# A change to a kernel

A Trainium2 kernel in Tile. Each change is traced through the code before it is run; then its result is given, and at the end why.

## The inputs

From the reference program:

~~~python
D_MODEL = 1024
BATCH = 1
SEQ = 1024
DEPTH = 1
HEAD_DIM = 64
ATTN_HEADS_PER_GROUP = 8
DILATED_GROUPS = ((128, 1), (512, 4), (2048, 16))
N_GROUPS = 3
ATTN_WIDTH = ATTN_HEADS_PER_GROUP * HEAD_DIM
N_ATTN_HEADS = N_GROUPS * ATTN_HEADS_PER_GROUP
QBLOCK = 128
N_BUCKETS = 32
MAX_DISTANCE = 2048
RWKV_HEADS = 8
RWKV_HEAD_SIZE = 64
RWKV_WIDTH = RWKV_HEADS * RWKV_HEAD_SIZE
DECAY_LORA = 64
AAA_LORA = 64
GN_EPS = 64e-5
RMS_EPS = 1e-6
QKV_COLS = 3 * N_GROUPS * ATTN_WIDTH
OFF_ATTN_GATE = QKV_COLS
OFF_RWKV = OFF_ATTN_GATE + ATTN_WIDTH
RWKV_SHIFT_COLS = 3 * RWKV_WIDTH + DECAY_LORA + AAA_LORA
OFF_RWKV_GATE = OFF_RWKV + RWKV_SHIFT_COLS
OFF_MERGE = OFF_RWKV_GATE + RWKV_WIDTH
IN_COLS = OFF_MERGE + 2 * D_MODEL
kernel_name = "hybrid_dilated_attn_rwkv7_gated_merge"
_drawn_inputs = setup_inputs
def setup_inputs(seed: int = 0) -> dict:
    key = jax.random.key(seed)
    ks = jax.random.split(key, 20)
    f32 = jnp.float32
    nrm = lambda k, shape: jax.random.normal(k, shape, f32)
    L = DEPTH
    return {
        "x": nrm(ks[0], (BATCH, SEQ, D_MODEL)),
        "pre_norm_gain": 1.0 + 0.05 * nrm(ks[1], (L, D_MODEL)),
        "w_in": nrm(ks[2], (L, D_MODEL, IN_COLS)) * D_MODEL ** -0.5,
        "rel_bias": 0.5 * nrm(ks[3], (N_BUCKETS, N_ATTN_HEADS)),
        "rwkv_shift_mix": jax.random.uniform(ks[4], (L, RWKV_SHIFT_COLS), f32),
        "rwkv_w0": jax.random.uniform(ks[5], (L, RWKV_WIDTH), f32, -6.0, 1.0),
        "rwkv_w_up": nrm(ks[6], (L, DECAY_LORA, RWKV_WIDTH)) * 0.5 * DECAY_LORA ** -0.5,
        "rwkv_a0": 0.5 * nrm(ks[7], (L, RWKV_WIDTH)),
        "rwkv_a_up": nrm(ks[8], (L, AAA_LORA, RWKV_WIDTH)) * 0.5 * AAA_LORA ** -0.5,
        "rwkv_k_k": 0.85 + 0.05 * nrm(ks[9], (L, RWKV_WIDTH)),
        "rwkv_k_a": 1.0 + 0.05 * nrm(ks[10], (L, RWKV_WIDTH)),
        "rwkv_r_k": 0.1 * nrm(ks[11], (L, RWKV_HEADS, RWKV_HEAD_SIZE)),
        "rwkv_ln_w": 1.0 + 0.05 * nrm(ks[12], (L, RWKV_WIDTH)),
        "rwkv_ln_b": 0.01 * nrm(ks[13], (L, RWKV_WIDTH)),
        "w_up_attn": nrm(ks[14], (L, ATTN_WIDTH, D_MODEL)) * ATTN_WIDTH ** -0.5,
        "w_up_rwkv": nrm(ks[15], (L, RWKV_WIDTH, D_MODEL)) * RWKV_WIDTH ** -0.5,
        "w_out": nrm(ks[16], (L, D_MODEL, D_MODEL)) * D_MODEL ** -0.5,
        "post_norm_gain": 1.0 + 0.05 * nrm(ks[17], (L, D_MODEL)),
    }
def setup_inputs(seed=0):
    import zlib
    import numpy as np
    out = dict(_drawn_inputs(seed))
    spreads = {}
    factors = {'rwkv_w_up': 3.391, 'rwkv_ln_b': 8.0}
    for name, (base, spread) in spreads.items():
        noise = np.random.default_rng([zlib.crc32(name.encode()), seed]).standard_normal(out[name].shape)
        drawn = base * np.exp(spread * noise) if base else spread * noise
        out[name] = __import__('jax').numpy.asarray(drawn.astype(out[name].dtype))
    for name, factor in factors.items():
        out[name] = (out[name] * factor).astype(out[name].dtype)
    return out
~~~

## The kernel

This version passes the check below. Parts that the changes do not touch are left out, as marked.

~~~python
# ... lines 1 to 6 stand in the diff
from concourse.masks import make_identity
from concourse._compat import with_exitstack
F32 = mybir.dt.float32
F32R = mybir.dt.float32r
AF = mybir.ActivationFunctionType
ALU = mybir.AluOpType
PSUM = bass.MemoryType.PSUM
DRAM = bass.MemoryType.DRAM
P = 128
S = 1024
D = 1024
KT = 8
HD = 64
NH = 8
NPAIR = 4
AW = 512
RW = 512
# ... lines 24 to 28 left out
OFF_GB = 8320
RMS_EPS = 1e-6
GN_EPS = 64e-5
C = 64
NC_ALL = S // C
# ... lines 34 to 47 stand in the diff
GROUPS = ((128, 1), (512, 4), (2048, 16))
def attention_units():
    units, off = [], 0
    for n in range(8):
        w = 128 if n == 0 else 256
        units.append((0, n, 128 * n + 128 - w, w, off, 256 - w))
        off += w
    for n in range(8):
        w = 128 if n % 2 == 0 else 256
        units.append((1, n, 128 * n + 128 - w, w, off, 512 - w))
        off += w
    for n in range(8):
        units.append((2, n, 128 * n, 128, off, 512))
# ... lines 61 to 65 left out
def constant_tables():
    import numpy as np
    onehot = np.zeros((32, 3, 384), np.float32)
    fill = np.full((1, 3, 384), NEG, np.float32)
    for g, (window, dil) in enumerate(GROUPS):
        steps = window // dil if g < 2 else 63
        rel = np.arange(steps + 1)
# ... lines 73 to 77 left out
        fill[0, g, 255 - rel] = 0.0
    i, t = np.arange(P)[:, None], np.arange(P)[None, :]
    own, other = i // C == 0, t // C == 0
    src, dst = i % C, t % C
    gmask = np.zeros((P, 2, P), np.float32)
    for h in range(2):
        b, a = (~own, ~other) if h == 0 else (own, other)
        gmask[:, h] = np.where(a, src < dst, src <= dst) * np.where(b, -1.0, 1.0)
    t = np.arange(C)[None, :]
    lmask = ((src // 32 == t // 32) & (src % 32 >= 16) & (t % 32 < 16)).astype(np.float32)
    sel = np.zeros((2, 4, 4, 2, HD), np.float32)
    for h in range(2):
        for r in range(4):
            sel[h, r, r, h] = 1.0
    return dict(onehot=onehot.reshape(32, 1152), fill=fill.reshape(1, 1152), gmask=gmask.reshape(P, 2 * P), lmask=lmask,
                sel=sel.reshape(8, 512))
class Kernel:
# ... lines 95 to 101 stand in the diff
        for k0 in range(0, kt, 4):
            st = self.wst.tile([P, 4, P], F32, name="wstage", tag="wstage")
            nc.sync.dma_start(st, src[k0 * P:(k0 + 4) * P, col0:col0 + P].rearrange("(k p) c -> p k c", p=P))
            hi = self.whl.tile([P, 4, P], F32R, name="whi", tag="whi")
            lo = self.whl.tile([P, 4, P], F32R, name="wlo", tag="wlo")
            self.split(st, hi, lo)
            out += [(hi[:, k], lo[:, k]) for k in range(4)]
        return out
    def split(self, x, hi, lo):
        if self.hi_on_dve:
            self.nc.vector.tensor_copy(hi, x)
# ... lines 113 to 149 stand in the diff
    def gview(self, t, g, half):
        if g == 0:
            return self.nat(t, half)
        if g == 1:
            return t.rearrange("p (r i c) -> p c r i", r=4, c=4)[:, 2 * half:2 * half + 2]
# ... lines 155 to 161 left out
    def start(self):
# ... lines 163 to 170 left out
        self.hstack = ExitStack()
        self.hpool = self.hstack.enter_context(tc.tile_pool(name="hT", bufs=1, side="right"))
        self.w_in = a["w_in"][0]
        self.sstack = ExitStack()
        self.small = self.sstack.enter_context(tc.tile_pool(name="small", bufs=1))
        self.ident = cst.tile([P, P], F32, name="ident")
        make_identity(nc, self.ident)
# ... lines 178 to 181 left out
        self.gain = cst.tile([P, KT], F32, name="gain")
# ... lines 183 to 186 left out
        with tc.tile_pool(name="xin", bufs=1) as xin, tc.tile_pool(name="xps", bufs=4, space=PSUM) as xps:
            tiles = []
            def load(t):
# ... lines 190 to 192 left out
                tiles.append(x)
# ... lines 194 to 197 left out
            for half in range(2):
                hh = self.hpool.tile([P, KT, 512], F32R, name=f"hh{half}")
                hl = self.hpool.tile([P, KT, 512], F32R, name=f"hl{half}")
                self.hT.append((hh, hl))
                if half:
                    self.w_wa = self.load_split(self.w_in, KT, OFF_WA)
                xs = []
                for j in range(4):
# ... lines 206 to 208 left out
                    sq = xin.tile([P, D], F32, name="sq", tag="sq", bufs=2)
                    st = xin.tile([P, 2], F32, name="st", tag="st", bufs=4)
                    if half:
                        nc.vector.tensor_tensor_reduce(sq, x, x, 1.0, 0.0, ALU.mult, ALU.add, st[:, 0:1])
                    else:
                        nc.scalar.activation(sq, x, AF.Square, accum_out=st[:, 0:1])
                    nc.scalar.activation(st[:, 1:2], st[:, 0:1], AF.Sqrt, bias=self.eps[:, 0:1], scale=1.0 / D)
                    nc.vector.reciprocal(st[:, 0:1], st[:, 1:2])
                    xn = xin.tile([P, D], F32, name="xn", tag="xn", bufs=5)
                    nc.vector.tensor_scalar(xn, x, st[:, 0:1], None, ALU.mult)
                    xs.append(xn)
                for k in range(KT):
                    ps = xps.tile([P, 512], F32, name="xT", tag="xT")
                    for j in range(4):
                        nc.tensor.transpose(ps[:, j * P:(j + 1) * P], xs[j][:, k * P:(k + 1) * P], self.ident)
                    nc.scalar.activation(hh[:, k], ps, AF.Copy, scale=self.gain[:, k:k + 1])
                    nc.vector.scalar_tensor_tensor(hl[:, k], ps, self.gain[:, k:k + 1], hh[:, k].bitcast(F32),
                                                   ALU.mult, ALU.subtract)
    def small_loads(self):
# ... lines 228 to 230 left out
        def cols(name, n):
            t = vecs[:, used[0]:used[0] + n]
            used[0] += n
            if name is None:
# ... lines 235 to 240 left out
        self.mix = cols("rwkv_shift_mix", 13)
# ... lines 242 to 245 left out
        self.r_k = cols("rwkv_r_k", 4)
# ... lines 247 to 249 left out
        self.waup = self.small.tile([P, RW], F32, name="waup")
        nc.sync.dma_start(self.waup[0:64], a["rwkv_w_up"][0])
        nc.sync.dma_start(self.waup[64:128], a["rwkv_a_up"][0])
        self.gmask = self.small.tile([P, 2, 2 * C], F32, name="gmask")
        nc.sync.dma_start(self.gmask.rearrange("p h t -> p (h t)"), a["gmask"])
        self.lmask = self.small.tile([P, C], F32, name="lmask")
        nc.sync.dma_start(self.lmask, a["lmask"])
    def bias_table(self):
        nc, tc, a = self.nc, self.tc, self.a
        self.bias_d = [self.dram.tile([P, 384], F32, name=f"bias_d{n}") for n in range(24)]
        with tc.tile_pool(name="bs", bufs=1) as bs, tc.tile_pool(name="bps", bufs=2, space=PSUM) as bps:
# ... lines 261 to 265 left out
            nc.sync.dma_start(fl, bass.AP(tensor=a["fill"].tensor, offset=a["fill"].offset, ap=[[0, 24], [1, 1152]]))
# ... lines 267 to 274 left out
    def bias_rows(self, n):
        self.nc.sync.dma_start(self.bias_d[n], self.bias_r[n:n + 1].to_broadcast([P, 384]))
    def rwkv(self):
# ... lines 278 to 280 left out
        self.ga_d = self.dram.tile([KT, P, S], F32, name="ga_d")
        self.tb_d = self.dram.tile([KT, P, S], F32, name="tb_d")
        with ExitStack() as ctx:
            pool = lambda **k: ctx.enter_context(tc.tile_pool(**k))
            self.rc = rc = pool(name="rc", bufs=1)
            self.rw = pool(name="rw", bufs=1)
            self.ps_ch = pool(name="ps_ch", bufs=1, space=PSUM)
            self.ps_y = pool(name="ps_y", bufs=1, space=PSUM)
            self.ps_g = pool(name="ps_g", bufs=2, space=PSUM)
            self.ps_i = pool(name="ps_i", bufs=1, space=PSUM)
            self.sgn = rc.tile([P, 1], F32, name="sgn")
            nc.vector.memset(self.sgn[0:C], -1.0)
            nc.vector.memset(self.sgn[C:], 1.0)
            for t in (self.w0, self.a0, self.k_a):
                nc.vector.tensor_scalar(t, t, 0.5, None, ALU.mult)
            nc.vector.tensor_scalar(self.k_a1, self.k_a, -1.0, 1.0, ALU.mult, ALU.add)
            self.blk = rc.tile([P, P], F32, name="blk")
            nc.vector.memset(self.blk, 0.0)
            nc.vector.memset(self.blk[0:64, 0:64], 1.0)
            nc.vector.memset(self.blk[64:128, 64:128], 1.0)
            self.hs = rc.tile([P, NPAIR, 2 * NPAIR], F32, name="hs")
            nc.vector.memset(self.hs, 0.0)
            for p in range(NPAIR):
                for h in range(2):
                    nc.vector.memset(self.hs[h * 64:h * 64 + 64, p, 2 * p + h:2 * p + h + 1], 1.0)
            self.selp = rc.tile([2 * NPAIR, NPAIR, P], F32, name="selp")
            ps = self.ps_g.tile([P, NPAIR, SEG], F32, name="pg", tag="pg")
            for p in range(NPAIR):
                nc.tensor.transpose(ps[0:2 * NPAIR, p], self.hs[:, p], self.ident)
            nc.vector.tensor_copy(self.selp, ps[0:2 * NPAIR])
            self.mhalf = rc.tile([P, 1], F32, name="mhalf")
            nc.vector.memset(self.mhalf, -0.5)
            self.smask = rc.tile([P, NPAIR * SEG], F32, name="smask")
            nc.vector.memset(self.smask, 1.0)
            nc.vector.memset(self.smask.rearrange("p (c t) -> p c t", t=C)[:, :, 0:1], 0.0)
            self.gt, self.tt = [], []
            for i in range(3):
                self.gt.append(rc.tile([P, 2, NPAIR, CPS, 2 * C], F32, name=f"gt{i}"))
            for i in range(2):
                self.tt.append(rc.tile([P, NPAIR, CPS, C], F32, name=f"tt{i}"))
            self.x_d = [self.dram.tile([NH * CPS, C, C], F32, name=f"x_d{i}") for i in range(2)]
            blank = self.t_("kk").rearrange("p a t -> p (a t)")
            nc.vector.memset(blank, 0.0)
            for x_d in self.x_d:
                nc.sync.dma_start(x_d.rearrange("m (a s) t -> (m a) (s t)", a=P // (NH * CPS)), blank)
            self.st = self.rw.tile([P, NPAIR, HD], F32, name="state", tag="state", bufs=2)
            nc.vector.memset(self.st, 0.0)
            self.wa_d = self.dram.tile([P, S], F32, name="wa_d")
            raw = self.rw.tile([P, 1 + S], F32, name="waraw", tag="bk")
            wa = self.rw.tile([P, S], F32, name="wa0", tag="ar", bufs=3)
            nc.vector.memset(raw[:, 0:1], 0.0)
            self.proj(OFF_WA, lambda half, ps: nc.scalar.copy(self.nat(raw[:, 1:], half), self.pview(ps, 0)), self.w_wa)
            for t0 in range(0, S, 512):
                d = self.t_("q").rearrange("p a t -> p (a t)")
                nc.gpsimd.tensor_tensor(d, raw[:, t0:t0 + 512], raw[:, t0 + 1:t0 + 513], ALU.subtract)
                nc.vector.scalar_tensor_tensor(wa[:, t0:t0 + 512], d, self.mix[:, 12:13],
                                               raw[:, t0 + 1:t0 + 513], ALU.mult, ALU.add)
                nc.scalar.activation(wa[0:64, t0:t0 + 512], wa[0:64, t0:t0 + 512], AF.Tanh)
                nc.sync.dma_start(self.wa_d[:, t0:t0 + 512], wa[:, t0:t0 + 512])
            self.raw_d = self.dram.tile([3, NPAIR, P, 1 + S], F32, name="raw_d")
# ... lines 341 to 385 stand in the diff
        def evac(half, ps):
            t = self.ev.tile([P, 512], F32, name="tb", tag="zt")
            if g:
                nc.scalar.activation(t, ps, AF.Tanh, scale=0.5)
            else:
                nc.vector.tensor_copy(t, ps)
            nc.sync.dma_start((self.ga_d, self.tb_d)[g][d, :, half * 512:half * 512 + 512], t)
        return self.proj_steps((OFF_GA, OFF_GB)[g] + d * P, evac)
    def span_chunks(self, span):
        nc = self.nc
        def chunk(p, i):
            def evac(ps):
                t = self.ev.tile([P, HALF], F32, name="rv", tag="zt")
                nc.scalar.copy(t.rearrange("p (i r) -> p r i", r=16), ps.rearrange("p (r i) -> p r i", i=32))
# ... lines 400 to 421 stand in the diff
            def evac(half, ps):
                t = self.ev.tile([P, 512], F32, name="zt", tag="zt")
                nc.scalar.activation(t, ps, AF.Tanh, scale=0.5)
                nc.vector.scalar_tensor_tensor(t, t, 1.0, ps, ALU.add, ALU.mult)
                nc.sync.dma_start(self.szr_d[hp, :, half * 512:half * 512 + 512], t)
            return self.proj_steps(OFF_ZR + hp * P, evac)
# ... lines 428 to 454 stand in the diff
        v4 = lambda t: t.rearrange("p a (c t) -> p a c t", t=C)
        c, cm = self.t_("c"), self.t_("cm")
        nc.vector.tensor_scalar(sig, sig, 1.0, None, ALU.add)
        nc.vector.tensor_tensor_scan(flat(c), self.smask, flat(sig), 0.0, ALU.mult, ALU.add)
        nc.gpsimd.tensor_tensor(cm, c, sig, ALU.subtract)
        q = self.t_("q")
        kk = self.t_("kk")
# ... lines 462 to 481 stand in the diff
        nc.gpsimd.tensor_tensor(ar[:, :, :, C:], v4(r), v4(ew), ALU.mult)
        nc.vector.scalar_tensor_tensor(kk, aa, 1.0, kk, ALU.add, ALU.mult)
        nc.vector.scalar_tensor_tensor(bk[:, :, :, 0:C], v4(kk), 0.5, v4(ei), ALU.mult, ALU.mult)
        for p in pairs:
# ... lines 486 to 514 stand in the diff
        nm, nb = NH * CPS, C // 16
        tin_d, x_d = self.dram.tile([nm, C, C], F32, name=f"tin_d{s}"), self.x_d[s % 2]
        half = lambda d, h: d[h * nm // 2:(h + 1) * nm // 2].rearrange("m s t -> s m t")
        for h in range(2):
            nc.sync.dma_start(half(tin_d, h), gt[own[h], h, :, :, own[h]].rearrange("q p c t -> q (p c) t"))
        x = self.rw.tile([nb * nm, 16, 16], F32, name="xinv", tag="ys")
# ... lines 521 to 523 left out
        tm = self.rw.tile([nb * nm, 64], F32, name="xtmp", tag="xtmp", bufs=1)
        for j in range(1, 15):
            n = 15 - j
            o = tm[:, :j * n].rearrange("p (m n) -> p m n", n=n)
            nc.vector.tensor_tensor(o, x[:, 0:j, j:j + 1].to_broadcast([nb * nm, j, n]),
                                    x[:, j:j + 1, j + 1:].to_broadcast([nb * nm, j, n]), ALU.mult)
            nc.vector.tensor_tensor(x[:, 0:j, j + 1:], x[:, 0:j, j + 1:], o, ALU.add)
# ... lines 531 to 537 stand in the diff
        nm = NH * CPS
# ... lines 539 to 583 stand in the diff
        bkt = self.rw.tile([P, NPAIR, 2, CPS, HD], F32, name="bkt", tag="bkt", bufs=2)
        uv = self.rw.tile([P, NPAIR, 2, CPS, HD], F32, name="uv", tag="uv", bufs=2)
# ... lines 586 to 606 stand in the diff
        yt = self.rw.tile([P, NPAIR, 2, HD], F32, name="yt", tag="yt", bufs=YB)
# ... lines 608 to 614 stand in the diff
            nc.gpsimd.tensor_tensor(sw, st, wc[:, :, ch].to_broadcast([P, NPAIR, HD]), ALU.mult)
# ... lines 616 to 653 stand in the diff
        n = 2 * NPAIR
        d = self.t_("d")
        dh = d.rearrange("p a (h c) -> p (a h) c", h=2)
        sm = self.rw.tile([P, n], F32, name="sm", tag="sm", bufs=2)
        nc.vector.tensor_reduce(sm, yt, mybir.AxisListType.X, ALU.add)
        nc.vector.tensor_scalar(sm, sm, -1.0 / HD, None, ALU.mult)
        nc.vector.tensor_tensor(dh, yt, sm[:, :, None].to_broadcast([P, n, HD]), ALU.add)
        nc.scalar.activation(yt, dh, AF.Square)
        nc.vector.tensor_reduce(sm, yt, mybir.AxisListType.X, ALU.add)
# ... lines 663 to 677 stand in the diff
        self.split(src, hi, lo)
        return hi, lo
    def up(self, w, parts, d, evac):
        nc = self.nc
        w = self.load_split(w, NPAIR, d * P)
        for half in range(2):
            ps = self.acc.tile([P, 512], F32, name="acc", tag="acc")
            c = slice(half * 512, half * 512 + 512)
            for k, ((oh, ol), (hi, lo)) in enumerate(zip(parts, w)):
                nc.tensor.matmul(ps, hi, oh[:, c], start=k == 0, stop=False)
                nc.tensor.matmul(ps, hi, ol[:, c], start=False, stop=False)
                nc.tensor.matmul(ps, lo, oh[:, c], start=False, stop=k == NPAIR - 1)
            evac(half, ps)
    def attention(self):
# ... lines 692 to 695 left out
        with ExitStack() as ctx:
            pool = lambda **k: ctx.enter_context(tc.tile_pool(**k))
            self.at = at = pool(name="at", bufs=1, side="right")
            early = ExitStack()
            self.ae = ae = early.enter_context(tc.tile_pool(name="ae", bufs=1))
# ... lines 701 to 703 left out
            for i in range(2):
                b = ae.tile([P, 640], F32, name=f"bias{i}")
                nc.vector.memset(b[:, 512:], NEG)
                self.bias.append(b)
# ... lines 708 to 716 left out
    def attn_pair(self, hp):
        nc = self.nc
        at = self.at
        for i in range(2):
            b = self.bias[i]
            for g in range(3):
                src = self.bias_d[g * 8 + 2 * hp + i]
                band = lambda off, rows, n: bass.AP(tensor=src.tensor, offset=src.offset + off, ap=[[383, rows], [1, n]])
# ... lines 725 to 729 left out
        st = self.ae.tile([P, 3, 2, 2, 8], F32, name="st", tag="st", bufs=2)
        nums = []
        for g in range(3):
# ... lines 733 to 736 left out
            own = (slice(0, 64), slice(64, 128))
            def queries(half, ps):
                for h in range(2):
                    a, b = own[h], own[1 - h]
                    hi, pv = self.gview(qs2[h][a], g, half), self.pview(ps[a], g)
                    nc.scalar.activation(hi, pv, AF.Copy, scale=0.125)
                    nc.vector.scalar_tensor_tensor(self.gview(qs2[h][b], g, half), pv, 0.125, hi.bitcast(F32),
                                                   ALU.mult, ALU.subtract)
            def keys(half, ps):
                for h in range(2):
                    a, b = own[h], own[1 - h]
                    hi, pv = self.gview(ks2[h][a], g, half), self.pview(ps[a], g)
                    nc.scalar.copy(hi, pv)
                    nc.gpsimd.tensor_copy(self.gview(ks2[h][b], g, half), hi.bitcast(F32))
                    nc.vector.tensor_tensor(self.gview(kl[h][a], g, half), pv, hi.bitcast(F32), ALU.subtract)
# ... lines 752 to 754 left out
            for h in range(2):
                l = self.ae.tile([P, max(GROUP_COLS)], F32, name=f"L{h}", tag=f"L{h}", bufs=2)
                L.append(l)
                for _, n, k0, w, l0, bo in units:
# ... lines 759 to 763 left out
                    nc.vector.tensor_tensor_reduce(l[:, l0:l0 + w], ps[:, :w], self.bias[h][:, bo:bo + w],
                                                   1.0, -3.0e38, ALU.add, ALU.max, st[:, gi, 0, h, n:n + 1])
                nm = self.ae.tile([P, 8], F32, name="nm", tag="nm", bufs=2)
                nc.vector.tensor_scalar(nm, st[:, gi, 0, h], -1.0, None, ALU.mult)
                for _, n, k0, w, l0, bo in units:
                    ls = l[:, l0 - GROUP_BASE[g]:l0 - GROUP_BASE[g] + w]
                    nc.scalar.activation(ls, ls, AF.Exp, bias=nm[:, n:n + 1], scale=1.0,
# ... lines 771 to 805 left out
        for half in range(2):
# ... lines 807 to 812 left out
    def weighted_values(self, g, h, L, v, num):
        nc, at = self.nc, self.at
        keys = {}
        for _, n, k0, w, l0, bo in (u for u in UNITS if u[0] == g):
# ... lines 817 to 828 left out
        for batch in batches:
# ... lines 830 to 839 left out
            for kb, qs in batch:
                runs = [qs] if len({n // 4 for n, _ in qs}) == 1 else [[q] for q in qs]
                for run in runs:
# ... lines 843 to 845 left out
                    nc.tensor.matmul(pv[half][:, c0:c0 + w], v[:, kb, h], ph[:, cols], start=fresh[half], stop=False,
                                     skip_group_check=True)
# ... lines 848 to 851 left out
        rows = slice(h * 64, h * 64 + 64)
        for half in range(2):
# ... lines 854 to 856 left out
    def group_weights(self, st):
        nc, at = self.nc, self.at
        ps = self.ps_w.tile([P, 512], F32, name="pw", tag="pw")
# ... lines 860 to 888 left out
        wt = t[:, 1].rearrange("q g (c i) -> q g c i", c=4)
# ... lines 890 to 908 left out
    def finish(self):
        nc, tc, a = self.nc, self.tc, self.a
        with ExitStack() as ctx:
# ... lines 912 to 925 left out
            part = lambda d, half, dt: fin.tile([P, 512], dt, name="ml", tag=f"ml{d}{half}")
            m = [[part(d, half, F32) for half in range(2)] for d in range(KT)]
            pg = fin.tile([P, D], F32, name="pgain")
# ... lines 929 to 963 left out
            first = fin.tile([P, 8, 512], F32, name="first")
            for half in range(2):
                wh, wl = (w0, w1)[half]
                for t in range(8):
                    st = sums[:, t]
# ... lines 969 to 973 left out
                    sq = quarter("sq")
# ... lines 975 to 991 left out
    def wout_part(self, w, cb, k0):
        hi, lo = w
        st = self.wst.tile([P, 4, P], F32, name="wstage", tag="wstage")
# ... lines 995 to 1009 left out
def kernel(**inputs):
# ... lines 1011 to 1016 left out
    arrays, args = {}, {}
    given = {n: _np.ascontiguousarray(inputs[n]) for n in _INS}
    given.update(constant_tables())
    for name, a in given.items():
        arrays[f"in_{name}_dram"] = a
        args[name] = nc.dram_tensor(f"in_{name}_dram", a.shape, _mybir.dt.from_np(a.dtype), kind="ExternalInput").ap()
    args["out"] = nc.dram_tensor("out_0_dram", (1, S, D), _mybir.dt.float32, kind="ExternalOutput").ap()
# ... lines 1024 to 1027 left out
~~~

## The check

Each version is built for the chip and then run in the instruction-level simulator with its race detector on. The run must end, and the outputs must be finite and agree with the reference within bounds. A version can fail by a data race, a semaphore race, a deadlock, NaN or inf, wrong values, a read of memory that it has not written, or a refusal by the build. The simulator fills memory that was never written with NaN and refuses most reads of bytes that still belong to an earlier tile. Tile gives a tile its slot at its first write; tiles of one tag take their slots in the order in which the code first writes them, while other ready work may be reordered; a deadlock over slots is found when the kernel is built.

## Change 1, to the kernel above

~~~diff
--- before.py
+++ after.py
@@ -1,6 +1,6 @@
 import itertools
 import math
-from contextlib import ExitStack, nullcontext
+from contextlib import ExitStack
 import concourse.bass as bass
 import concourse.tile as tile
 from concourse import mybir
@@ -34,14 +34,14 @@
 SEG = 128
 NSEG = S // SEG
 HALF = 512
-OFFS = 6000
-ORDER = "dripg"
-INV = (1, 2, 4, 5)
 YB = 2
 BVB = 2
-NFREE = 12
 EARLY = 2
-FILL = 48 * 13
+PROLOGUE = (("0", 24), ("0", 10), ("0", 10), ("0", 8), ("0", 44), ("0", 4), ("0", 4), ("1", 12), ("1", 16), ("1", 12),
+            ("f", 4), ("f", 4), ("1", 8), ("1", 24), ("0", 8), ("0", 8), ("0", 8), ("1", 0), ("1", 6), ("0", 6), ("2", 0),
+            ("f", 8))
+SLOTS = ("taafh", "af", "ah", "ef", "eaa", "eb")
+FILLS = 6 * [6 * [18]] + [6 * [14], 6 * [10]]
 CPS = SEG // C
 KAPPA = math.exp(-0.5)
 NEG = -1.0e30
@@ -95,7 +95,7 @@
     def __init__(self, ctx, tc, args):
         self.tc, self.nc, self.ctx, self.a = tc, tc.nc, ctx, args
         self.hi_on_dve = False
-        self.mark = None
+        self.pinned = False
     def load_split(self, src, kt, col0):
         nc = self.nc
         out = []
@@ -113,37 +113,53 @@
         else:
             self.nc.scalar.copy(hi, x)
         self.nc.gpsimd.tensor_tensor(lo, x, hi.bitcast(F32), ALU.subtract)
-    def queued(self):
-        return self.tc.issue_after(self.mark) if self.mark is not None else nullcontext()
+    def mm(self, *args, **kw):
+        ins = self.nc.tensor.matmul(*args, **kw)
+        if self.pinned:
+            self.tc.keep_in_program_order(ins)
+        return ins
+    def tr(self, *args):
+        ins = self.nc.tensor.transpose(*args)
+        if self.pinned:
+            self.tc.keep_in_program_order(ins)
     def proj(self, col0, evac, w=None):
         for _ in self.proj_steps(col0, evac, w):
             pass
     def proj_steps(self, col0, evac, w=None):
         nc = self.nc
         w = w or self.load_split(self.w_in, KT, col0)
+        yield
         for half in range(2):
             ps = self.acc.tile([P, 512], F32, name="acc", tag="acc")
             hh, hl = self.hT[half]
             for k, (hi, lo) in enumerate(w):
                 for j, (wt, x) in enumerate(((hi, hh), (hi, hl), (lo, hh))):
                     yield
-                    with self.queued():
-                        nc.tensor.matmul(ps, wt, x[:, k], start=k == 0 and j == 0, stop=k == KT - 1 and j == 2)
+                    self.mm(ps, wt, x[:, k], start=k == 0 and j == 0, stop=k == KT - 1 and j == 2)
             evac(half, ps)
+    def ahead(self, chunks):
+        chunks = list(chunks)
+        if chunks:
+            next(chunks[0])
+        for c, after in zip(chunks, chunks[1:] + [None]):
+            if after is not None:
+                next(after)
+            next(c)
+            yield
+            yield from c
     def span_steps(self, col0, span, evac):
         nc = self.nc
         w = self.load_split(self.w_in, KT, col0)
+        yield
         ps = self.acc.tile([P, 512], F32, name="acc", tag="acc")
         part = lambda half, lo, k: self.hT[half][lo][:, k].rearrange("p (r i) -> p r i", i=64)[
             :, :, 32 * span:32 * span + 32]
         for k, (hi, lo) in enumerate(w):
             for j, (wt, x) in enumerate(((hi, 0), (hi, 1), (lo, 0))):
                 yield
-                with self.queued():
-                    for half in range(2):
-                        nc.tensor.matmul(ps[:, half * 256:half * 256 + 256], wt, part(half, x, k),
-                                         start=k == 0 and j == 0 and half == 0, stop=k == KT - 1 and j == 2,
-                                         skip_group_check=True)
+                for half in range(2):
+                    self.mm(ps[:, half * 256:half * 256 + 256], wt, part(half, x, k),
+                            start=k == 0 and j == 0 and half == 0, stop=k == KT - 1 and j == 2, skip_group_check=True)
         evac(ps)
     def nat(self, t, half):
         return t.rearrange("p (i r) -> p r i", r=16)[:, 8 * half:8 * half + 8]
@@ -341,45 +357,41 @@
             zero = rc.tile([P, 3 * NPAIR], F32, name="zero")
             nc.vector.memset(zero, 0.0)
             nc.sync.dma_start(self.raw_d.rearrange("i p q t -> q (i p) t")[:, :, 0:1], zero[:, :, None])
-            for f in self.span_chunks(0):
-                for _ in f:
-                    pass
-            fill = self.span_chunks(1) + self.z_chunks() + [self.gate(d, 1) for d in range(KT)] + [
-                self.gate(d, 0) for d in range(EARLY)]
-            free, fill = itertools.chain(*fill[:NFREE]), itertools.chain(*fill[NFREE:])
-            segs = []
-            for i in range(2):
-                segs.append(self.rwkv_inputs(i))
-                self.rwkv_gram(segs[i])
-            self.rwkv_inverse(segs[0])
-            self.rwkv_rows(segs[0])
+            spans, fill = self.span_chunks(0), itertools.chain(self.span_chunks(1), self.z_chunks(), (
+                self.gate(d, 1) for d in range(KT)), (self.gate(d, 0) for d in range(EARLY)))
+            first, fill = self.ahead(spans[:8]), self.ahead(spans[8:] + list(fill))
+            for _ in first:
+                pass
+            self.pinned = True
+            def run(n):
+                for _ in range(n):
+                    next(fill, None)
+            self.segs = {}
+            none = iter(())
+            prep = [self.rwkv_prep(i) for i in range(NSEG)] + 3 * [none]
+            rows = self.rwkv_rows(0)
+            for g, n in PROLOGUE:
+                next(rows if g == "f" else prep[int(g)])
+                run(n)
             for i in range(NSEG):
-                with tc.high_priority():
-                    steps = self.rwkv_chain(segs[i])
-                with tc.high_priority(offset=OFFS):
-                    for what in ORDER:
-                        if what == "p" and i > 0:
-                            self.rwkv_post(segs[i - 1])
-                        if what == "d" and i + 1 < NSEG:
-                            self.rwkv_inverse(segs[i + 1], steps)
-                        if what == "r" and i + 1 < NSEG:
-                            self.rwkv_rows(segs[i + 1])
-                        if what == "i" and i + 2 < NSEG:
-                            segs.append(self.rwkv_inputs(i + 2))
-                        if what == "g" and i + 2 < NSEG:
-                            self.rwkv_gram(segs[i + 2])
+                chain = self.rwkv_chain(self.segs[i])
+                rows = self.rwkv_rows(i + 1) if i + 1 < NSEG else none
+                post = self.rwkv_post(self.segs[i - 1]) if i else none
+                work = dict(t=prep[i], e=prep[i + 1], a=prep[i + 2], b=prep[i + 3], f=rows, h=post)
+                for slot, n in zip(SLOTS, FILLS[i]):
+                    with tc.high_priority():
+                        next(chain)
+                    for g in slot:
+                        next(work[g], None)
+                    run(n)
                 for n in range(3 * i, 3 * i + 3):
                     self.bias_rows(n)
-                if i == 0:
-                    for _ in free:
-                        pass
-                for u in range(n := FILL * (i + 1) // NSEG - FILL * i // NSEG):
-                    self.mark = steps[u * len(steps) // n]
-                    next(fill)
+            self.pinned = False
+            post = self.rwkv_post(self.segs[NSEG - 1])
+            for _ in post:
+                pass
             for _ in fill:
                 pass
-            self.mark = None
-            self.rwkv_post(segs[NSEG - 1])
         self.sstack.close()
     def gate(self, d, g):
         nc = self.nc
@@ -400,22 +412,6 @@
                 nc.sync.dma_start(self.raw_d[i, p, :, 1 + span * HALF:1 + (span + 1) * HALF], t)
             return self.span_steps(OFF_R + i * RW + p * P, span, evac)
         return [chunk(p, i) for i in range(3) for p in range(NPAIR)]
-    def by_head(self, q, floor):
-        nc = self.nc
-        n = 2 * NPAIR
-        ps = self.ps_g.tile([P, NPAIR, SEG], F32, name="pg", tag="pg")
-        for p in range(NPAIR):
-            nc.tensor.matmul(ps[:, 0, 2 * p:2 * p + 2], q[:, p], self.hs[:, p, 2 * p:2 * p + 2], start=True, stop=True)
-        rn = self.rw.tile([P, n], F32, name="rn", tag="rn", bufs=2)
-        nc.vector.tensor_scalar(rn, ps[:, 0, 0:n], floor, None, ALU.max)
-        nc.gpsimd.tensor_tensor(rn, rn, self.mhalf.to_broadcast([P, n]), ALU.pow)
-        nc.tensor.transpose(ps[0:n, 1], rn, self.ident)
-        rt = self.rw.tile([n, SEG], F32, name="rt", tag="rt")
-        nc.vector.tensor_copy(rt, ps[0:n, 1])
-        out = self.ps_g.tile([P, NPAIR, SEG], F32, name="pg", tag="pg")
-        for p in range(NPAIR):
-            nc.tensor.matmul(out[:, p], self.selp[:, p], rt, start=True, stop=True)
-        return out
     def z_chunks(self):
         nc = self.nc
         def chunk(hp):
@@ -428,27 +424,29 @@
         return [chunk(hp) for hp in range(NPAIR)]
     def t_(self, tag, bufs=1):
         return self.rw.tile([P, NPAIR, SEG], F32, name=tag, tag=tag, bufs=bufs)
-    def rwkv_inputs(self, s):
+    def rwkv_prep(self, s):
         nc = self.nc
         col = lambda t, p: t[:, p:p + 1]
         pairs = range(NPAIR)
-        r, k, v = self.t_("r", 2), self.t_("k"), self.t_("v", 2)
-        for i, (dst, m0) in enumerate(((r, 0), (k, 4), (v, 8))):
+        r, k = self.t_("r", 2), self.t_("k")
+        def shifted(i, dst):
             raw = self.rw.tile([P, NPAIR, 1 + SEG], F32, name="raw", tag="raw", bufs=2)
             nc.sync.dma_start(raw, self.raw_d[i].rearrange("p q t -> q p t")[:, :, s * SEG:s * SEG + SEG + 1])
             d = self.t_("cm")
             nc.gpsimd.tensor_tensor(d, raw[:, :, 0:SEG], raw[:, :, 1:], ALU.subtract)
             for p in pairs:
-                nc.vector.scalar_tensor_tensor(dst[:, p], d[:, p], self.mix[:, m0 + p:m0 + p + 1], raw[:, p, 1:],
+                nc.vector.scalar_tensor_tensor(dst[:, p], d[:, p], self.mix[:, 4 * i + p:4 * i + p + 1], raw[:, p, 1:],
                                                ALU.mult, ALU.add)
+        shifted(0, r)
+        shifted(1, k)
+        yield
         sig, aa = self.t_("sig"), self.t_("aa")
         wa = self.rw.tile([P, SEG], F32, name="wa", tag="wa", bufs=2)
         nc.sync.dma_start(wa, self.wa_d[:, s * SEG:(s + 1) * SEG])
         for lo, dst, b0 in ((0, sig, self.w0), (64, aa, self.a0)):
             ps = self.ps_g.tile([P, NPAIR, SEG], F32, name="pg", tag="pg")
             for p in pairs:
-                nc.tensor.matmul(ps[:, p], self.waup[lo:lo + 64, p * P:(p + 1) * P],
-                                 wa[lo:lo + 64], start=True, stop=True)
+                self.mm(ps[:, p], self.waup[lo:lo + 64, p * P:(p + 1) * P], wa[lo:lo + 64], start=True, stop=True)
             for p in pairs:
                 nc.scalar.activation(dst[:, p], ps[:, p], AF.Tanh, bias=col(b0, p), scale=0.5)
         flat = lambda t: t.rearrange("p a t -> p (a t)")
@@ -462,20 +460,29 @@
         for p in pairs:
             nc.scalar.activation(kk[:, p], k[:, p], AF.Copy, scale=col(self.k_k, p))
         nc.scalar.activation(q, kk, AF.Square)
-        nc.vector.tensor_tensor(kk, kk, self.by_head(q, 1e-24), ALU.mult)
+        yield
+        n = 2 * NPAIR
+        ps = self.ps_g.tile([P, NPAIR, SEG], F32, name="pg", tag="pg")
+        for p in pairs:
+            self.mm(ps[:, 0, 2 * p:2 * p + 2], q[:, p], self.hs[:, p, 2 * p:2 * p + 2], start=True, stop=True)
+        rn = self.rw.tile([P, n], F32, name="rn", tag="rn", bufs=2)
+        nc.vector.tensor_scalar(rn, ps[:, 0, 0:n], 1e-24, None, ALU.max)
+        nc.gpsimd.tensor_tensor(rn, rn, self.mhalf.to_broadcast([P, n]), ALU.pow)
+        yield
+        self.tr(ps[0:n, 1], rn, self.ident)
+        rt = self.rw.tile([n, SEG], F32, name="rt", tag="rt")
+        nc.vector.tensor_copy(rt, ps[0:n, 1])
+        yield
+        ps = self.ps_g.tile([P, NPAIR, SEG], F32, name="pg", tag="pg")
+        for p in pairs:
+            self.mm(ps[:, p], self.selp[:, p], rt, start=True, stop=True)
+        nc.vector.tensor_tensor(kk, kk, ps, ALU.mult)
         ew, ewm, ei = self.t_("q"), cm, self.t_("sig")
-        wc = self.rw.tile([P, NPAIR, CPS, 1], F32, name="wc", tag="wc", bufs=2)
+        wc = self.rw.tile([P, NPAIR, CPS, 1], F32, name="wc", tag="wc", bufs=3)
         nc.scalar.activation(ew, c, AF.Exp, scale=-0.5 * KAPPA)
         nc.scalar.activation(ewm, cm, AF.Exp, scale=-0.5 * KAPPA)
         nc.scalar.activation(ei, c, AF.Exp, scale=0.5 * KAPPA)
         nc.vector.tensor_copy(wc, v4(ew)[:, :, :, C - 1:C])
-        return dict(s=s, r=r, k=k, v=v, kk=kk, aa=aa, ew=ew, ewm=ewm, ei=ei, wc=wc)
-    def rwkv_gram(self, sg):
-        nc = self.nc
-        s, r, k, kk, aa, ew, ewm, ei, wc = (sg[n] for n in ("s", "r", "k", "kk", "aa", "ew", "ewm", "ei", "wc"))
-        col = lambda t, p: t[:, p:p + 1]
-        pairs = range(NPAIR)
-        v4 = lambda t: t.rearrange("p a (c t) -> p a c t", t=C)
         ar = self.rw.tile([P, NPAIR, CPS, 2 * C], F32, name="ar", tag="ar", bufs=3)
         bk = self.rw.tile([P, NPAIR, CPS, 2 * C], F32, name="bk", tag="bk")
         nc.gpsimd.tensor_tensor(ar[:, :, :, 0:C], v4(kk), v4(ewm), ALU.mult)
@@ -486,29 +493,33 @@
             nc.scalar.activation(aa[:, p], aa[:, p], AF.Identity, bias=col(self.k_a1, p), scale=col(self.k_a, p))
         nc.gpsimd.tensor_tensor(k, k, aa, ALU.mult)
         nc.gpsimd.tensor_tensor(bk[:, :, :, C:], v4(k), v4(ei), ALU.mult)
+        for p in pairs:
+            nc.scalar.activation(r[:, p], r[:, p], AF.Copy, scale=col(self.r_k, p))
+        nc.gpsimd.tensor_tensor(r, r, k, ALU.mult)
         bw = []
         for p0 in (0, 2):
             t = self.rw.tile([P, 2, CPS, 2 * C], F32, name="bw", tag=f"bw{p0}")
             nc.gpsimd.tensor_tensor(t, bk[:, p0:p0 + 2], wc[:, p0:p0 + 2].to_broadcast([P, 2, CPS, 2 * C]), ALU.mult)
             bw.append(t)
-        for p in pairs:
-            nc.scalar.activation(r[:, p], r[:, p], AF.Copy, scale=col(self.r_k, p))
-        nc.gpsimd.tensor_tensor(r, r, k, ALU.mult)
         gt, tt = self.gt[s % 3], self.tt[s % 2]
         own = (slice(0, C), slice(C, 2 * C))
         for p0 in (0, 2):
+            yield
             ps = [self.ps_g.tile([P, 2, CPS, 2 * C], F32, name="pg", tag="pg") for _ in range(2)]
             for p, ch, i, j in itertools.product(range(2), range(CPS), range(2), range(2)):
                 for h in range(2):
                     u, w = (own[i], own[1 - i])[h], (own[j], own[1 - j])[h]
-                    nc.tensor.matmul(ps[h][u, p, ch, w], bk[own[h], p0 + p, ch, own[1 - i]],
-                                     ar[own[h], p0 + p, ch, own[1 - j]], start=True, stop=True)
+                    self.mm(ps[h][u, p, ch, w], bk[own[h], p0 + p, ch, own[1 - i]],
+                            ar[own[h], p0 + p, ch, own[1 - j]], start=True, stop=True)
             for h in range(2):
                 nc.vector.tensor_tensor(gt[:, h, p0:p0 + 2].rearrange("q p c t -> q (p c) t"),
                                         ps[h].rearrange("q p c t -> q (p c) t"),
                                         self.gmask[:, h, None].to_broadcast([P, 2 * CPS, 2 * C]), ALU.mult)
+        v = self.t_("v", 2)
+        shifted(2, v)
         self.rwkv_blocks(s, gt)
-        sg.update(ar=ar, gt=gt, bw=bw, tt=tt)
+        sg = self.segs[s] = dict(s=s, r=r, v=v, wc=wc, ar=ar, gt=gt, bw=bw, tt=tt)
+        yield from self.rwkv_inverse(sg)
     def rwkv_blocks(self, s, gt):
         nc = self.nc
         own = (slice(C, 2 * C), slice(0, C))
@@ -531,7 +542,7 @@
         nc.vector.memset(x.rearrange("p s t -> p (s t)")[:, 0:256:17], 1.0)
         for j in range(nb):
             nc.sync.dma_start(block(x_d, j), x[j * nm:(j + 1) * nm])
-    def rwkv_inverse(self, sg, marks=None):
+    def rwkv_inverse(self, sg):
         nc = self.nc
         gt, tt, x_d = sg["gt"], sg["tt"], self.x_d[sg["s"] % 2]
         own = (slice(C, 2 * C), slice(0, C))
@@ -539,45 +550,41 @@
         each = [(p, ch, h) for p in range(NPAIR) for ch in range(CPS) for h in range(2)]
         half = lambda d, h: d[h * nm // 2:(h + 1) * nm // 2].rearrange("m s t -> s m t")
         rows = lambda t, h: t[own[h]].rearrange("q p c t -> q (p c) t")
-        after = lambda i: self.tc.issue_after(marks[i]) if marks else nullcontext()
         sq = lambda name, tag: self.rw.tile([P, NPAIR, CPS, C], F32, name=name, tag=tag)
-        d, dt, qt = sq("xd", "xd"), sq("xt", "xt"), sq("xq", "d")
+        d, dt = sq("xd", "xd"), sq("xt", "xt")
         for h in range(2):
             nc.sync.dma_start(rows(d, h), half(x_d, h))
         flat = lambda t: t.rearrange("q p c t -> q (p c t)")
-        with self.tc.issue_after(self.dve_mark) if marks else nullcontext():
-            nc.vector.transpose(flat(dt), flat(d))
+        nc.vector.transpose(flat(dt), flat(d))
         psum = lambda: self.ps_i.tile([P, NPAIR, CPS, C], F32, name="pi", tag="pi")
+        yield
+        ps, qt = psum(), sq("xq", "d")
+        for p, ch, h in each:
+            self.mm(ps[own[h], p, ch], gt[own[h], h, p, ch, own[h]], dt[own[h], p, ch], start=True, stop=True)
+        nc.vector.tensor_tensor(qt, ps, self.lmask[:, None, None].to_broadcast([P, NPAIR, CPS, C]), ALU.mult)
+        yield
         ps = psum()
-        with after(INV[0]):
-            for p, ch, h in each:
-                nc.tensor.matmul(ps[own[h], p, ch], gt[own[h], h, p, ch, own[h]], dt[own[h], p, ch], start=True,
-                                 stop=True)
-        nc.vector.tensor_tensor(qt, ps, self.lmask[:, None, None].to_broadcast([P, NPAIR, CPS, C]), ALU.mult)
-        ps = psum()
-        with after(INV[1]):
-            for p, ch, h in each:
-                nc.tensor.matmul(ps[own[h], p, ch], qt[own[h], p, ch], d[own[h], p, ch], start=True, stop=True)
+        for p, ch, h in each:
+            self.mm(ps[own[h], p, ch], qt[own[h], p, ch], d[own[h], p, ch], start=True, stop=True)
         nc.vector.tensor_tensor(tt, ps, d, ALU.add)
         dt = sq("xt", "xt")
         nc.vector.transpose(flat(dt), flat(tt))
         lo, hi = (slice(64, 96), slice(0, 32)), (slice(96, 128), slice(32, 64))
+        yield
         ps, qt = psum(), sq("xq", "d")
-        with after(INV[2]):
-            for p, ch, h in each:
-                nc.tensor.matmul(ps[hi[h], p, ch, 0:32], gt[lo[h], h, p, ch, hi[h]], dt[lo[h], p, ch, 0:32],
-                                 start=True, stop=True)
+        for p, ch, h in each:
+            self.mm(ps[hi[h], p, ch, 0:32], gt[lo[h], h, p, ch, hi[h]], dt[lo[h], p, ch, 0:32], start=True, stop=True)
         for h in range(2):
             nc.scalar.copy(qt[hi[h], :, :, 0:32], ps[hi[h], :, :, 0:32])
+        yield
         ps = psum()
-        with after(INV[3]):
-            for p, ch, h in each:
-                nc.tensor.matmul(ps[lo[h], p, ch, 32:64], qt[hi[h], p, ch, 0:32], tt[hi[h], p, ch, 32:64], start=True,
-                                 stop=True)
+        for p, ch, h in each:
+            self.mm(ps[lo[h], p, ch, 32:64], qt[hi[h], p, ch, 0:32], tt[hi[h], p, ch, 32:64], start=True, stop=True)
         for h in range(2):
             nc.scalar.copy(tt[lo[h], :, :, 32:64], ps[lo[h], :, :, 32:64])
-    def rwkv_rows(self, sg):
-        nc = self.nc
+        yield
+    def rwkv_rows(self, s):
+        nc, sg = self.nc, self.segs[s]
         r, v, bw = sg["r"], sg["v"], sg["bw"]
         flat = lambda t: t.rearrange("p a t -> p (a t)")
         halves = (slice(0, 64), slice(64, 128))
@@ -586,21 +593,23 @@
         for ch in range(CPS):
             ps = self.ps_g.tile([P, NPAIR, P], F32, name="pg", tag="pg")
             for p in range(NPAIR):
-                nc.tensor.transpose(ps[:, p], bw[p // 2][:, p % 2, ch], self.ident)
+                self.tr(ps[:, p], bw[p // 2][:, p % 2, ch], self.ident)
             nc.scalar.activation(bkt[:, :, 1, ch], ps[:, :, HD:], AF.Copy, scale=self.sgn)
             nc.scalar.activation(bkt[halves[1], :, 0, ch], ps[halves[0], :, 0:HD], AF.Copy, scale=-1.0)
             nc.scalar.copy(bkt[halves[0], :, 0, ch], ps[halves[1], :, 0:HD])
+            yield
         ps = self.ps_g.tile([P, NPAIR, SEG], F32, name="pg", tag="pg")
         for p in range(NPAIR):
-            nc.tensor.transpose(ps[:, p], v[:, p], self.ident)
+            self.tr(ps[:, p], v[:, p], self.ident)
         for ch in range(CPS):
             for h in range(2):
                 nc.scalar.copy(uv[halves[h], :, h, ch], ps[halves[ch], :, h * HD:h * HD + HD])
         ps = self.ps_g.tile([P, NPAIR, SEG], F32, name="pg", tag="pg")
-        nc.tensor.matmul(flat(ps), self.blk, flat(r), start=True, stop=True)
+        self.mm(flat(ps), self.blk, flat(r), start=True, stop=True)
         bv = self.t_("bv", BVB)
         nc.vector.tensor_tensor(bv, ps, v, ALU.mult)
         sg.update(bkt=bkt, uv=uv, bv=bv)
+        yield
     def rwkv_chain(self, sg):
         nc = self.nc
         ar, gt, bkt, uv, tt, wc = (sg[n] for n in ("ar", "gt", "bkt", "uv", "tt", "wc"))
@@ -608,7 +617,6 @@
         sg["yt"] = yt
         own = (slice(0, C), slice(C, 2 * C))
         each = [(p, h, own[h], own[1 - h]) for p in range(NPAIR) for h in range(2)]
-        marks = []
         for ch in range(CPS):
             st = self.st
             sw = self.rw.tile([P, NPAIR, HD], F32, name="sw", tag="sw", bufs=1)
@@ -616,38 +624,33 @@
             py = [self.ps_y.tile([P, NPAIR, HD], F32, name="rhs", tag=f"rhs{h}") for h in range(2)]
             rs = self.rw.tile([P, NPAIR, HD], F32, name="rhs_s", tag="rhs_s", bufs=1)
             for p, h, w, u in each:
-                nc.tensor.matmul(py[h][:, p], gt[w, h, p, ch], uv[w, p, h, ch], start=p == 0, stop=False,
-                                 skip_group_check=True)
+                self.mm(py[h][:, p], gt[w, h, p, ch], uv[w, p, h, ch], start=p == 0, stop=False,
+                        skip_group_check=True)
             for part in range(2):
                 for p, h, w, u in each:
-                    last = nc.tensor.matmul(py[h][(u, w)[part], p], ar[w, p, ch, own[part]], st[w, p], start=False,
-                                            stop=False, skip_group_check=True)
-                if part == 0:
-                    marks.append(last.ins)
-            dve = nc.vector.tensor_copy(rs[own[0]], py[1][own[0]])
-            if ch == 0:
-                self.dve_mark = dve.ins
+                    self.mm(py[h][(u, w)[part], p], ar[w, p, ch, own[part]], st[w, p], start=False, stop=False,
+                        skip_group_check=True)
+            nc.vector.tensor_copy(rs[own[0]], py[1][own[0]])
             nc.scalar.copy(rs[own[1]], py[0][own[1]])
+            yield
             ps = self.ps_ch.tile([P, NPAIR, HD], F32, name="upd", tag="ch")
             for p, h, w, u in each:
-                last = nc.tensor.matmul(ps[u, p], tt[u, p, ch], rs[u, p], start=True, stop=True)
-            marks.append(last.ins)
+                self.mm(ps[u, p], tt[u, p, ch], rs[u, p], start=True, stop=True)
             nc.vector.tensor_copy(uv[own[0], :, 1, ch], ps[own[0]])
             nc.scalar.copy(uv[own[1], :, 0, ch], ps[own[1]])
+            yield
             ps = self.ps_ch.tile([P, NPAIR, HD], F32, name="snew", tag="ch")
             for p, h, w, u in each:
-                last = nc.tensor.matmul(ps[w, p], bkt[:, p, h, ch], uv[:, p, h, ch], start=True, stop=True)
-            marks.append(last.ins)
+                self.mm(ps[w, p], bkt[:, p, h, ch], uv[:, p, h, ch], start=True, stop=True)
             sn = self.rw.tile([P, NPAIR, HD], F32, name="state", tag="state", bufs=2)
             nc.vector.tensor_tensor(sn, ps, sw, ALU.add)
             for p, h, w, u in each:
-                last = nc.tensor.matmul(py[h][w, p], gt[u, h, p, ch, w], uv[u, p, h, ch], start=False, stop=True,
-                                        skip_group_check=True)
+                self.mm(py[h][w, p], gt[u, h, p, ch, w], uv[u, p, h, ch], start=False, stop=True,
+                        skip_group_check=True)
             for h in range(2):
                 nc.scalar.copy(yt[ch * C:ch * C + C, :, h], py[h][own[h]])
             self.st = sn
-            marks.append(last.ins)
-        return marks
+            yield
     def rwkv_post(self, sg):
         nc = self.nc
         yt = sg["yt"].rearrange("p a h c -> p (a h) c")
@@ -663,15 +666,17 @@
         nc.vector.tensor_scalar(sm, sm, 1.0 / HD, GN_EPS, ALU.mult, ALU.add)
         nc.gpsimd.tensor_tensor(sm, sm, self.mhalf.to_broadcast([P, n]), ALU.pow)
         nc.gpsimd.tensor_tensor(dh, dh, sm[:, :, None].to_broadcast([P, n, HD]), ALU.mult)
+        yield
         ps = self.ps_g.tile([P, NPAIR, SEG], F32, name="pg", tag="pg")
         for p in range(NPAIR):
-            nc.tensor.transpose(ps[:, p], d[:, p], self.ident)
+            self.tr(ps[:, p], d[:, p], self.ident)
         o = self.t_("ys")
         for p in range(NPAIR):
             nc.scalar.activation(o[:, p], ps[:, p], AF.Identity, bias=self.ln_b[:, p:p + 1], scale=self.ln_w[:, p:p + 1])
         nc.gpsimd.tensor_tensor(o, o, sg["bv"], ALU.add)
         t0 = sg["s"] * SEG
         nc.sync.dma_start(self.orw_d.rearrange("k p t -> p k t")[:, :, t0:t0 + SEG], o)
+        yield
     def up_split(self, pool, k, src, name):
         hi = pool.tile([P, S], F32R, name=f"{name}h{k}", tag=f"{name}h{k}", bufs=1)
         lo = pool.tile([P, S], F32R, name=f"{name}l{k}", tag=f"{name}l{k}", bufs=1)
~~~

### Trace

1. Hunks, in order.
   - Imports: `nullcontext` goes.
   - Constants: `PROLOGUE`, `SLOTS`, `FILLS` replace `OFFS`, `ORDER`, `INV`, `NFREE`, `FILL`.
   - `mm`/`tr` wrap PE calls and pin them with `keep_in_program_order`; `proj_steps` and `span_steps` yield once after the weight load; `ahead` loads one chunk early.
   - `rwkv`: the driver now interleaves generators.
   - `by_head` is inlined in `rwkv_prep`, which joins inputs, gram and inverse. `wc` goes from 2 to 3 buffers; the v shift moves behind the gram; the r scaling moves before `bw`.
   - `rwkv_inverse`, `rwkv_rows`, `rwkv_chain`, `rwkv_post` become generators; the marks go.

2. Yields of `rwkv_prep`. #1 comes after the r and k shifts, #2 after `q` Square, #3 after `rn`, #4 after `rt`, #5 at the gram's first trip (with `ar`, `bk`, `bw` done), #6 after gram p0=0. #7 covers gram p0=2, v, blocks, `self.segs[s]` and the inverse's load and transpose. #8 to #11 are the four inverse products. That makes 11. `rwkv_rows` yields 3 times, `rwkv_chain` 3 per chunk over CPS=2, so 6, and `rwkv_post` 2.

3. Does `PROLOGUE` exhaust a generator, given `next` without a default? "0" appears 7+3+1=11 times, "1" 3+2+2=7, "2" once, "f" 3. Each count is at most the yields available. The first "f" follows the seventh "0", so `self.segs[0]` exists when `rwkv_rows(0)` starts its body. No StopIteration arises.

4. Main loop counts. `SLOTS` gives t 1, a 6, b 1, e 3, f 3, h 2.
   - At i=0, prep[2] goes from 1 to 7, prep[1] from 7 to 10, prep[3] to 1. prep[0] is already at 11, and `next(work[g], None)` absorbs its end.
   - At i=1, t takes prep[1] to 11 and prep[3] reaches 7.
   - At i=7, t finishes prep[7]; e, a and b are `none`. `prep` has 8+3 entries and the largest index is 10.

   The six chain steps meet six slots, and `zip` pairs six with six fills.

5. Is `tt` complete before the chain reads it? Its last write is #11, `nc.scalar.copy(tt[lo[h], ...])`. It is emitted by "t" in slot 0, after chain step 1, which reads only `gt`, `uv`, `ar` and `st`. `tt` is first read in step 2, in slot 1. `bkt` and `uv` of segment i+1 come from three f's in slots 0, 1 and 3 of iteration i, a whole iteration earlier. `self.segs[i+1]` is set by #7 in slot 4 of iteration i-1, or in the prologue for segment 1.

6. Does the v shift read `raw_d` before anything in program order writes it? `first` runs only `spans[:8]`, the r and k chunks. The four v chunks of span 0 lead `fill`. In `ahead`, one chunk gives 24 yields (one explicit, 23 from `yield from`); the 24th product and the evacuation come with the next call. Four chunks therefore need 97 calls. Fills before the seventh "0": 24+10+10+8+44+4=100. 100 exceeds 97, so all four `rv` DMAs are traced before `shifted(2, v)`, by a margin of three calls.

7. The same question for span 1. Segment 3 reads columns 384 to 512, and span 0 writes 1 to 512; column 0 has the `zero` DMA. Segment 4 needs span 1. Its #1 is the b of i=1, slot 5. Calls by then: prologue 228, plus 108, plus 5·18=90, or 426. The span-1 r and k chunks end at call 96+192+1=289. v ends at 385, and segment 4's #7 falls in i=2. Both are covered.

8. Total fill: 16 span chunks·24=384, plus 14 two-half chunks·48=672, or 1056. The schedule calls 228+648+84+60=1020. `for _ in fill` drains the rest, so `tb_d`, `szr_d` and the early `ga_d` are all written.

9. Tags with one buffer, in program order.
   - `cm`, `sig`, `aa`, `kk`, `c`, `q`, `k`: only one prep is between #2 and #5 at a time. #1 of the next is in slot 5 and #7 follows #5.
   - `d`: t (#11 reads qt), h (post writes), h in slot 2 (last read), e #8 in slot 3, #9, #10. Each holder ends first.
   - `ys`: post in slot 2, `xinv` in slot 4.
   - `bw0`/`bw2`: f, f in slots 0 and 1 read them; #5 rewrites in slot 2. In the prologue both f's precede the fifth "1".
   - `xd`: #9 of segment i+1 is slot 4's e, before the a that makes #7 of i+2.

10. `xt`: #7 of segment i+2 (slot 4) first-writes a new `xt` while the second `dt` of i+1 is still to be read by #10 in slot 5. Can pinned PE order turn this into a cycle? The blocked instruction is a DVE transpose; its first PE reader is #8 of i+2, in the next iteration. #10 needs `dt`, `gt` and the `pi` bank, all produced earlier. PE reaches #10 without that transpose, the slot frees, and the transpose then runs. A delay, not a cycle.

11. `r`, two buffers: in the prologue "2" first-writes r2 while r0 is still read by the third f, `self.mm(flat(ps), self.blk, flat(r), ...)`. There are no PE instructions in "2" and its fill is 0. The third f needs v0, two `pg` banks and ACT copies, none of them from r2. The release of r0 is reachable. In steady state r_{i+1} ends in slot 3 and r_{i+3} starts in slot 5.

12. Tags with several buffers.
    - `wc` and `ar`, three: #5 of i+2 while chain i still reads; i, i+1, i+2 make three. With two, `wc` would have been short.
    - `bv`: post i-1 reads in slot 2, and bv_{i+1} is written in slot 3.
    - `yt`: post i-1 reads in slot 0; chain i writes the other buffer.
    - `gt[s % 3]`: segment i+2 replaces i-1, whose chain is over. `tt[s % 2]`: #9 of i+1 replaces i-1, likewise.

13. PSUM `pg`, two banks: `ps` from #3 stays held until #4's `rt` copy. Between them stands one f in the loop, and two in the prologue ("1", "f", "f", "1"). Would the second f need the held bank? Slots come from a free pool, so it takes the bank the first f's ACT copies release. Each f holds one bank and its readers wait for nothing in #4. The gram's pair comes after #4. `pi` is filled and evacuated inside each step. `ch`, `rhs0` and `rhs1` keep their order, with `start=p == 0` clearing each `rhs` bank; the Trainium skill's PSUM page confines that clear to the bank, so interleaved products elsewhere do not disturb the open sum.

14. Arithmetic order. `ar` reads `r` before the Copy scales it; `r*k` follows `k*aa`; `kk` uses `aa` before the Identity. The moved r lines touch nothing that `bw` reads. `kk` times `ps` has one PSUM input, which the PSUM page allows on VectorE. Space growth is one tiny `wc`.

15. Removed marks were ordering hints; data waits come from tile accesses. `ahead` may first-write weights into slots the current chunk holds, yet that chunk's products do not depend on them. The buffer counts of `whl` and `acc` and any left-out use of `queued` are not printed.

16. No fault was found. The riskiest new read is `shifted(2, v)` of segment 0 against `raw_d`, closed by 100 fill calls against 97. Next come the early `xt` and `r` writes, closed by PE work that never depends on them. The version is expected to pass; what remains is how the unseen pool sizes and the pinned order fare in the builder.

Verdict before the run: it passes the check (chance of passing: 82 in 100).

### Result

The version passed the check. It also gave the right result on a Trainium2 chip.

## Why change 1 passed

A near version produced NaN or inf:

~~~text
NonfiniteError: raw_d_509 has 16384 nan elements, 24.8062015503876%
~~~

From that version to this one:

~~~diff
--- before.py
+++ after.py
@@ -38,5 +38,5 @@
 BVB = 2
 EARLY = 2
-PROLOGUE = (("0", 24), ("0", 10), ("0", 10), ("0", 8), ("0", 36), ("0", 0), ("0", 4), ("1", 12), ("1", 16), ("1", 12),
+PROLOGUE = (("0", 24), ("0", 10), ("0", 10), ("0", 8), ("0", 44), ("0", 4), ("0", 4), ("1", 12), ("1", 16), ("1", 12),
             ("f", 4), ("f", 4), ("1", 8), ("1", 24), ("0", 8), ("0", 8), ("0", 8), ("1", 0), ("1", 6), ("0", 6), ("2", 0),
             ("f", 8))
~~~

The tightest place is the DMA in `shifted(2, v)` of segment 0. It reads `raw_d[2]`, and the four v chunks of span 0 are now traced by `fill`, interleaved with `prep[0]`. Each chunk takes 24 calls, with its evacuation on the call after, so `nc.sync.dma_start(self.raw_d[i, p, ...], t)` for p=3 is traced at call 97. Before the seventh "0", `PROLOGUE` makes 24+10+10+8+44+4=100 calls. Tile derives waits from the accesses traced so far, so the read waits for all four writes.

The near version has 36 and 0 in place of 44 and 4: 88 calls. Three chunks are stored (call 73), and the fourth has 15 of its 24 products. The read is then traced before its writer and nothing makes it wait. The message fits exactly: the segment's view holds 128·4·129=66048 elements, and one pair without column 0, which the `zero` DMA fills, is 128·128=16384, or 24.806%. That the pair is p=3 is likely, since the message does not name it.

The deciding rule, that the writer must be traced before the reader, comes from how Tile draws waits from traced accesses; the message confirms it through unwritten NaN. The near version on a chip: not run.

The trace in hindsight. The forecast was right. Step 6 decided it: 100 calls against 97, "a margin of three calls". The recount agrees, and the near version's 88 lies below 97. The other totals also recount: 228 prologue calls, 426 against 289 and 385, 1020 of 1056. One detail in step 5 is false: chain step 1 does not read only `gt`, `uv`, `ar` and `st`, since `nc.gpsimd.tensor_tensor(sw, st, wc[:, :, ch]...` also reads `wc` there. It is harmless, because `wc` is written in `rwkv_prep` before yield #5 and `tt` is still first read in step 2. The pass settles the doubts left open over unprinted pool sizes (step 15) and over the early `xt` and `r` writes (steps 10 and 11): no slot deadlock was found, and the result was right on the chip. Step 15 rested on left-out lines. The trace named no fault.

To carry over. When producers of a DRAM scratch tensor become generator steps interleaved with their consumer, count the steps run before the consumer's read is traced, including the extra call that reaches the last evacuation, and compare that with the steps the last producer needs.
